# A change to a kernel

A Trainium2 kernel in raw Bass. Each change is traced through the code before it is run; then its result is given, and at the end why.

## The inputs

From the reference program:

~~~python
D_MODEL = 1024
BATCH = 1
SEQ = 1024
DEPTH = 1
CHUNK = 64
D_POOL = D_MODEL // 2
POOL_WINDOWS = (2, 4, 8, 16)
POOL_GROUPS = len(POOL_WINDOWS)
POOL_GC = D_POOL // POOL_GROUPS
D_MLSTM = D_MODEL // 2
N_HEADS = 4
HEAD_DIM = D_MLSTM // N_HEADS
CONV_K = 4
N_GROUPS = 4
EXPERTS_PER_GROUP = 8
N_EXPERTS = N_GROUPS * EXPERTS_PER_GROUP
TOP_K = 2
D_EXPERT = D_MODEL // 2
MOE_BLOCK = 128
EPS = 1e-6
SPLIT_SIZES = (D_POOL, D_MLSTM, D_MLSTM, D_MLSTM, D_MLSTM, N_HEADS, N_HEADS, D_MODEL, D_MODEL)
N_IN = sum(SPLIT_SIZES)
DEPTH_2 = 2
D_INNER = 2 * D_MODEL
N_BRANCH = 4
BRANCH_W = D_INNER // N_BRANCH
HGRN_HEADS = 4
RET_HEADS = 4
RET_DECAY_EXP0 = 5.0
ROPE_BASE = 10000.0
SSM_HEAD_DIM = 64
SSM_HEADS = BRANCH_W // SSM_HEAD_DIM
SSM_GROUPS = 2
SSM_STATE = 128
SSM_CONV = 4
SSM_CONV_CH = BRANCH_W + 2 * SSM_GROUPS * SSM_STATE
SSM_DT_MIN = 0.001
SSM_DT_MAX = 0.1
GLA_HEADS = 4
GLA_KEY_W = BRANCH_W // 2
GLA_LOWRANK = 16
GLA_GATE_TEMP = 16.0
def setup_inputs(seed=0):
    out = dict(first_inputs(seed))
    for name, value in second_inputs(seed + 1).items():
        if name != "x":
            out[name + "_2"] = value
    return out
def setup_inputs(seed=0):
    import zlib
    import numpy as np
    out = dict(_drawn_inputs(seed))
    spreads = {}
    factors = {'b_rg': 8.0, 'ssm_a_log_2': 3.661, 'ssm_d_2': 8.0, 'ssm_norm_g_2': 2.908}
    for name, (base, spread) in spreads.items():
        noise = np.random.default_rng([zlib.crc32(name.encode()), seed]).standard_normal(out[name].shape)
        drawn = base * np.exp(spread * noise) if base else spread * noise
        out[name] = jnp.asarray(drawn.astype(out[name].dtype))
    for name, factor in factors.items():
        out[name] = (out[name] * factor).astype(out[name].dtype)
    return out
~~~

## The kernel

This version passes the check below. Parts that the changes do not touch are left out, as marked.

~~~python
from contextlib import ExitStack
import numpy as np
import concourse.bass as bass
from concourse import mybir
F32 = mybir.dt.float32
F32R = mybir.dt.float32r
I32 = mybir.dt.int32
U32 = mybir.dt.uint32
ALU = mybir.AluOpType
ACT = mybir.ActivationFunctionType
AX = mybir.AxisListType.X
EPS = 1e-6
# ... lines 13 to 24 left out
SHARED = {
# ... lines 26 to 33 left out
    "route_sums": "warm first_scale_mm hT_turn logit_mm scale_mm rank_mm tab_mm",
# ... lines 35 to 51 left out
    "expert_steps": "xT_lo we_lo hid hT2 picks yl folded",
# ... lines 53 to 64 left out
    def at(self, signal, *key):
        if self.dry:
            return None, 1
        return self.sem[HOME.get(signal, signal)], self.place[(signal,) + key]
# ... lines 69 to 116 left out
def build(nc, d, out):
    ctx = ExitStack()
    with ctx:
# ... lines 120 to 153 left out
        up, at = marks.up, marks.at
# ... lines 155 to 170 left out
        def brief(*key, end):
            banks.take(*key)
            banks.give(key, end)
# ... lines 174 to 387 left out
        def moe_plan():
# ... lines 389 to 394 left out
            brief("warm", 0, end=("warm", 0))
# ... lines 396 to 400 left out
            brief("warm", 1, end=("warm", 1))
            brief("table", end=("tab_gate",))
            brief("warm", 2, end=("warm", 2))
# ... lines 404 to 426 left out
                        rounds.take("wg", 0, p)
                if j < FIRST:
                    brief("gate", j, end=("hid", j))
                    brief("up", j, end=("hid", j))
                    if j:
                        rounds.take(*part(j - 1, 4))
                    expert_given(j, 0)
                    expert_given(j, 1)
                    if j:
                        rounds.take(*part(j - 1, 5))
                    if j + 1 < FIRST:
                        rounds.take(*part(j + 1, 0))
                    expert_given(j, 2)
                    expert_given(j, 3)
                    if j + 1 < FIRST:
                        rounds.take(*part(j + 1, 1))
                        rounds.take(*part(j + 1, 2))
                    else:
                        rounds.take(*part(j, 4))
                        rounds.take(*part(j, 5))
                    wa.give(("xT", j, 0), ("gu_mm", j))
                    wa.give(("xT", j, 1), ("gu_mm", j))
                    wa.take("hid", j)
                if j == FIRST - 1:
                    wa.take("picks")
                if j:
                    brief("hT2", j - 1, end=("hT2", j - 1))
                if j + 1 < FIRST:
                    expert_start(j + 1)
                if j:
                    expert_given(j - 1, 4)
                if j + 1 < FIRST:
                    rounds.take(*part(j + 1, 3))
                if j:
                    expert_given(j - 1, 5)
                    expert_end(j - 1)
                loads()
            for k in range(8):
                brief("fold", k, 0, end=("folded", k, 0))
            brief("warm", 3, end=("warm", 3))
            early = dict(loose.free)
            fixed = dict(wa.free)
            for room, base in ((loose, 10), (rounds, 0)):
                for n, ends in room.free:
                    if n >= base:
                        fixed.update((pair_tile[room is rounds, n] + i, ends) for i in range(2))
            raws.free = [(i, early[i] + early[i + 1]) for i in range(2)]
            wss.free = [(i, early[3 + i]) for i in range(2)]
            loose.free = [(n, ends) for n, ends in loose.free if n > 4]
            for j in range(FIRST, NB):
                expert_start(j)
                for p in range(4):
                    loose.take("wg", j, p)
                for p in range(2):
                    loose.take("wd", j, p)
                for p in range(5):
                    rounds.take(*part(j, p))
                brief("gate", j, end=("hid", j))
                brief("up", j, end=("hid", j))
                for p in range(4):
                    expert_given(j, p)
                wa.give(("xT", j, 0), ("gu_mm", j))
                wa.give(("xT", j, 1), ("gu_mm", j))
                wa.take("hid", j)
                brief("hT2", j, end=("hT2", j))
                rounds.take(*part(j, 5))
                expert_given(j, 4)
                expert_given(j, 5)
                expert_end(j)
            wa.give(("r3",), ("yb", NB - 1, 1))
            for room, base in ((loose, 10), (rounds, 0)):
                for n, ends in room.free:
                    if n >= base:
                        for i in range(2):
                            wa.free.append((pair_tile[room is rounds, n] + i, ends))
            wss.free.append((2, dict(loose.free)[5]))
            stored = ((f"yb_out{NB % 2}", NB - 2), (f"yb_out{(NB - 1) % 2}", NB - 1))
            late = [i for i, ends in fixed.items() if {("yo_half", FIRST - 1), ("yo_mm", FIRST - 1)} & set(ends)]
            ready = [i for i in fixed if i not in late] + late
            for n in range(16):
# ... lines 507 to 512 stand in the diff
                wa.give(("ya", c, 1), ("ya_sum", c))
                wa.give(("ya", c, 0), ("yT_mm", c, 1))
                wa.take("sq", "mid", c)
                plan_turned_back(c)
            for c in range(4, 8):
                wa.give(("ya", c, 1), ("ya_sum", c))
            for c in range(4, 8):
                wa.give(("ya", c, 0), ("yT_mm", c, 1))
            banks.give(("rms", ("l", 0), 0), ("rms_ln", ("l", 0), 0))
            banks.take("rms", "mid", 0)
            for c in range(4):
                wa.give(("sq", "mid", c), ("sq_summed", "mid", c))
        def plan_second_half():
            for k in range(8):
                brief("fold", k, 1, end=("folded", k, 1))
            for key in (("picks",), ("yb", FIRST - 1), ("yl",)):
                wa.give(key, ("fold_mm", 7, 1))
            banks.take("rms", ("l", 0), 1)
            for c in range(4, 8):
                plan_turned_back(c)
                wa.take("sq", "mid", c)
            banks.give(("rms", ("l", 0), 1), ("rms_ln", ("l", 0), 1))
        pair_tile = {}
        def routing_room():
            wa.take("wrt")
            wa.take("R")
            order = {i: n for n, (i, _) in enumerate(wa.free)}
            chosen = set()
            for i in sorted((i for i in order if i + 1 in order), key=lambda i: max(order[i], order[i + 1])):
                if len(chosen) < 12 and not {i, i + 1} & chosen:
                    chosen |= {i, i + 1}
                    n = len(chosen) // 2 - 1
                    ends = dict(wa.free)
                    if n < 5:
                        rounds.free.append((n, ends[i] + ends[i + 1]))
                        pair_tile[True, n] = i
                        for k in range(2):
                            wa.take_piece(i + k, "rounded", n, k)
                    else:
                        pair_tile[False, 10] = i
                        for k in range(2):
                            wa.take_piece(i + k, "stg", 6 + k)
            for c in range(4):
                wa.take("stg", c)
                wa.give(("stg", c), (f"h2_out{c // 2}", c // 2 * 2 + 1))
            for nm in ("EH", "PL", "r3"):
                wa.take(nm)
            for c in (4, 5):
                wa.take_piece(wa.has["stg", c - 4], "stg", c)
                wa.give(("stg", c), ("h2_out2", 5))
            for n, nm in enumerate(("hot", "places")):
                wa.take_piece(wa.has["stg", 2 + n], nm, 0)
        def plan_row(c):
            for i in range(2):
                brief("hT", c, i, end=("stg", c, i))
        def loose_pieces():
            r, w = dict(raws.free), dict(wss.free)
            for n, ends in enumerate((r[0], r[0] + r[1], r[1], w[0], w[1], w[2])):
                loose.free.append((n, ends))
                piece_aps[n] = WR[:, n // 2, n % 2 * 2048:(n % 2 + 1) * 2048]
                rest_aps[n] = WRR[:, n // 2, n % 2 * 2048:(n % 2 + 1) * 2048]
            Hf = H[:, :, :].rearrange("p k t -> p (k t)")
            HHf = HH[:, :, :].rearrange("p k t -> p (k t)")
            for i in range(4):
                loose.free.append((6 + i, (("hT_turn", 3, 1),)))
                piece_aps[6 + i] = Hf[:, i * 2048:(i + 1) * 2048]
                rest_aps[6 + i] = HHf[:, i * 2048:(i + 1) * 2048]
            loose.free.append((10, (("h2_out3", 7),)))
            i = pair_tile[False, 10]
            piece_aps[10] = WA[:, i * 1024:(i + 2) * 1024]
            rest_aps[10] = WAR[:, i * 1024:(i + 2) * 1024]
        def expert_start(j):
            wa.take("xr", j)
            for i in range(2):
                brief("xT", j, i, end=("xT_lo", j, i))
            wa.give(("xr", j), ("xT_turn", j, 1))
            wa.take("xT", j, 0)
            wa.take("xT", j, 1)
        def part(j, p):
            return ("wg", j, p) if p < 4 else ("wd", j, p - 4)
# ... lines 593 to 801 left out
            start(0)
            a.wait_ge(*at("tab_gate"))
            for j in range(FIRST + 1):
                if 0 < j < FIRST:
                    scalar_expert_split(a, j - 1, 4)
                if 0 < j < FIRST:
                    turn(j - 1)
                if 0 < j < FIRST:
                    scalar_expert_split(a, j - 1, 5)
                if j + 1 < FIRST:
                    scalar_expert_split(a, j + 1, 0)
                if j == 0:
                    start(1)
                    for p in (1, 2):
                        scalar_expert_split(a, 1, p)
                if j < FIRST:
                    gate(j)
                if j == 0:
                    scalar_expert_split(a, 1, 3)
                elif j + 1 < FIRST:
                    start(j + 1)
                    for p in (1, 2, 3):
                        scalar_expert_split(a, j + 1, p)
                if j == FIRST - 1:
                    scalar_expert_split(a, j, 4)
                    turn(j)
                    scalar_expert_split(a, j, 5)
                if j:
                    close(j - 1)
            blocks = a.value_load(V["NBK"][0:1, 0:1], min_val=FIRST, max_val=NB)
            def block(j):
                if j == FIRST:
                    a.wait_ge(*at("zeroed"))
                start(j)
                for p in range(4):
                    scalar_expert_split(a, j, p)
                gate(j)
                turn(j)
                for p in (4, 5):
                    scalar_expert_split(a, j, p)
                close(j)
            extra_blocks(a, blocks, block, ["expert_acts", "yb_out0", "yb_out1"])
            for _, n in first_tiles(0):
                scalar_split(a, 0, n)
            for c in range(4):
                scalar_chunk_square(a, c)
            scalar_first_root(a, 0)
        def tensor_warm(t, place, times):
            free(t, banks, "warm", place)
            for _ in range(times):
                o = t.matmul(ps("warm", place), ones, CT[:, 0:512], start=True, stop=True)
            o.then_inc(*up("warm", place))
        def moe_tensor(t):
            V = views()
            tensor_scores(t, 6)
            tensor_square_sums(t, "ffn", 1)
            tensor_row(t, 0)
            tensor_scores(t, 7)
            tensor_row(t, 1)
            tensor_row_scale(t, 1)
            for c in (2, 3, 4):
                tensor_row(t, c)
            tensor_warm(t, 0, 4)
            b, OH = ps("rank"), V["EH"][:, 512:800]
            free(t, banks, "rank")
            t.wait_ge(*at("route", "OH"))
            t.wait_ge(*at("route", "none"))
            t.matmul(b[:, 0:288], strict, OH, start=True, stop=False)
            for j in range(8):
                n = 8 - j
                o = t.matmul(b[:, (j + 1) * 32:288].rearrange("p (c n) -> p c n", n=32), ones,
                             OH[:, j * 32:(j + 1) * 32].unsqueeze(1).broadcast_to([128, n, 32]), start=False, stop=j == 7)
            o.then_inc(*up("rank_mm"))
            for c in (5, 6, 7):
                tensor_row(t, c)
            tensor_warm(t, 1, 3)
            free(t, banks, "table")
            for k in range(2):
                t.wait_ge(*at("hot", k))
                for c in range(8):
# ... lines 882 to 888 stand in the diff
                    free(t, banks, "xT", j, i)
                    for q in range(4):
                        o = t.transpose(ps("xT", j, i)[:, q * 128:(q + 1) * 128],
                                        tl("xr", j)[:, (4 * i + q) * 128:(4 * i + q + 1) * 128], ident)
                    o.then_inc(*up("xT_turn", j, i))
            def hidden(j, between=None):
                hi, lo = (tl_rounded("xT", j, n) for n in range(2))
                free(t, banks, "gate", j)
                free(t, banks, "up", j)
                for k in range(8):
                    if k % 4 == 0:
                        t.wait_ge(*at("xT_lo", j, k // 4))
                    ks = slice(k * 128, (k + 1) * 128)
                    for n, nm in enumerate(("gate", "up")):
                        p = k // 4 * 2 + n
                        if k % 4 == 0:
                            t.wait_ge(*at("we_lo", j, p))
                        cs = slice(k % 4 * 512, (k % 4 + 1) * 512)
                        o = mm3(t, ps(nm, j), (hi[:, ks], lo[:, ks]), (rounded(j, p)[:, cs], rest_of(j, p)[:, cs]), k == 0, k == 7)
                    if k == 3:
                        o.then_inc(*up("gu_half", j))
                        if between is not None:
                            turn(between)
                        elif j == 0:
                            start(1)
                o.then_inc(*up("gu_mm", j))
            def turn(j):
                free(t, banks, "hT2", j)
                t.wait_ge(*at("hid", j))
                for q in range(4):
                    o = t.transpose(ps("hT2", j)[:, q * 128:(q + 1) * 128], tl("hid", j)[:, q * 128:(q + 1) * 128], ident)
                o.then_inc(*up("hT2_turn", j))
            def close(j, between=None):
                hi, lo = half(tl_rounded("hid", j), 1), half(tl_rounded("hid", j), 0)
                for i in range(2):
                    free(t, banks, "yo", j, i)
                t.wait_ge(*at("hT2", j))
                for k in range(4):
                    p = 4 + k // 2
                    if k % 2 == 0:
                        t.wait_ge(*at("we_lo", j, p))
                    ks = slice(k * 128, (k + 1) * 128)
                    for i in range(2):
                        cs = slice((k % 2 * 2 + i) * 512, (k % 2 * 2 + i + 1) * 512)
                        o = mm3(t, ps("yo", j, i), (hi[:, ks], lo[:, ks]), (rounded(j, p)[:, cs], rest_of(j, p)[:, cs]), k == 0, k == 3)
                    if k == 1:
                        o.then_inc(*up("yo_half", j))
                        if between is not None:
                            turn(between)
                o.then_inc(*up("yo_mm", j))
            start(0)
            for j in range(FIRST + 1):
                if j < FIRST:
                    hidden(j, j - 1 if j else None)
                if 0 < j < FIRST - 1:
                    start(j + 1)
                if j:
                    close(j - 1, j if j == FIRST - 1 else None)
            t.wait_ge(*at("picks"))
            tensor_fold(t, 0)
            tensor_warm(t, 3, 4)
            blocks = t.value_load(V["NBK"][0:1, 0:1], min_val=FIRST, max_val=NB)
            def block(j):
                start(j)
                hidden(j)
# ... lines 954 to 959 stand in the diff
                    tensor_gain_sum(t, c - 1)
            tensor_gain_sum(t, 3)
            for c in range(4):
                tensor_chunk_sum(t, c)
        def tensor_fold(t, i):
            picks = half(tl_rounded("picks"), i)
            for k0 in (0, 4):
                for k in range(k0, k0 + 4):
                    free(t, banks, "fold", k, i)
                    if i == 0 and k == k0:
                        t.wait_ge(*at("yb", FIRST - 1, k // 4))
                    t.matmul(ps("fold", k, i), tl_rounded("yb", FIRST - 1)[:, k * 128:(k + 1) * 128], picks, start=True, stop=False)
                if i == 0:
                    t.wait_ge(*at("yl", k0 // 4))
                for k in range(k0, k0 + 4):
                    t.matmul(ps("fold", k, i), tl_rounded("yl")[:, k * 128:(k + 1) * 128], picks, start=False, stop=True).then_inc(
                        *up("fold_mm", k, i))
        def vector_fold(v, i):
            for k in range(8):
                xs = X[:, k, token_half(i)]
                v.wait_ge(*at("fold_mm", k, i))
                v.tensor_tensor(xs, xs, ps("fold", k, i), ALU.add).then_inc(*up("folded", k, i))
            v.wait_ge(*at("folded", 7, i))
        def gsem(j):
            return f"gathered{j % 8}" if j < FIRST else f"gathered_block{j}"
        def moe_gpsimd(g):
            V = views()
            g.wait_ge(*at("tab_ix"))
            for n in range(4):
                g.wait_ge(*at(f"h2_out{n}", 2 * n + 1))
            def block(j):
                free(g, wa, "xr", j)
                if 8 <= j < FIRST:
                    g.wait_ge(*at(gsem(j - 8), "xr", j - 8))
                g.indirect_dma_start(out=tl("xr", j), out_offset=None, in_=h2d, in_offset=bass.IndirectOffsetOnAxis(
                    ap=V["TI"][:, j:j + 1].bitcast(U32), axis=0)).then_inc(*up(gsem(j), "xr", j, by=16))
            for j in range(FIRST):
                block(j)
            g.wait_ge(*at("n_blocks"))
            blocks = g.value_load(V["NBK"][0:1, 0:1], min_val=FIRST, max_val=NB)
            def extra(j):
                block(j)
                g.wait_ge(*at(f"yb_out{j % 2}", j))
            extra_blocks(g, blocks, extra, [])
            for j in (FIRST - 3, FIRST - 2):
                g.wait_ge(*at(f"yb_out{j % 2}", j))
            g.wait_ge(*at("zeroed"))
            g.wait_ge(*at("route", "rows"))
            for c in range(8):
                for k in range(2):
                    q = 2 * c + k
                    free(g, wa, "ya", c, k)
                    if q < 8:
                        g.wait_ge(*at(gsem(FIRST - 8 + q), "xr", FIRST - 8 + q))
                    else:
                        g.wait_ge(*at(f"gathered{q % 8}", "ya", c - 4, k))
                    g.indirect_dma_start(out=tl("ya", c, k), out_offset=None, in_=ybd, in_offset=bass.IndirectOffsetOnAxis(
                        ap=V["DI"][:, k * 8 + c:k * 8 + c + 1].bitcast(U32), axis=0)).then_inc(
                        *up(f"gathered{q % 8}", "ya", c, k, by=16))
        def moe_vector(v):
            V = views()
            gl, el, goh, es, far = (V[nm] for nm in ("gl", "el", "goh", "es", "far"))
            w = tl("wrt")
            blk = CT[:, C_BLK:C_BLK + 32]
            free(v, wa, "r3")
            v.tensor_scalar(far, blk, 31.0 * 128.0, None, ALU.subtract).then_inc(*up("route", "far"))
            free(v, wa, "EH")
            v.tensor_scalar(V["EH"][:, 768:800], blk, 0.0, None, ALU.mult).then_inc(*up("route", "none"))
            vector_expert_split(v, 0, 0)
            vector_expert_split(v, 0, 1)
            vector_row_scale(v, 1)
            v.wait_ge(*at("logit_mm"))
            v.wait_ge(*at("row_scale", 1))
            v.tensor_tensor(V["L"], ps("logit")[:, 0:288].rearrange("p (c n) -> p c n", n=36),
                            V["rcol"].unsqueeze(2).broadcast_to([128, 8, 36]), ALU.mult).then_inc(*up("route", "scaled"))
            v.wait_ge(*at("route", "scaled"))
            v.tensor_tensor(V["L"], V["L"], w[:, 288:324].unsqueeze(1).broadcast_to([128, 8, 36]), ALU.add).then_inc(*up("logits"))
            v.wait_ge(*at("logits"))
            def first_max(vals, n, mx, oh, ix, tag):
                io = iota[:, 0:n].unsqueeze(1).broadcast_to([128, 8, n])
# ... lines 1040 to 4325 left out
~~~

## The check

Each version is built for the chip and then run in the instruction-level simulator with its race detector on. The run must end, and the outputs must be finite and agree with the reference within bounds. A version can fail by a data race, a semaphore race, a deadlock, NaN or inf, wrong values, a read of memory that it has not written, or a refusal by the build. The simulator fills memory that was never written with NaN and refuses most reads of bytes that still belong to an earlier tile. The race detector takes semaphore waits and drains, with what follows from them, as order. Queue order serves between TensorE's matmuls and transposes, except in the row-tile case below; on another engine it does not order a compute instruction's write after an earlier compute instruction's read, whatever the distance. It also counts as data races, when nothing orders them, two engines on one PSUM bank and 32-partition quadrant, reads included; two matmuls from different row tiles of one tiling mode into one bank and quadrant; and two Pool instructions in which different Q7 cores both read or both write the same 16 partitions, the cores being counted from each operand's start partition. A wait on an engine's compute instruction covers its earlier compute instructions. Most reads of SBUF or PSUM bytes last written under another tensor's name are refused, padding included.

## Change 1, to the kernel above

~~~diff
--- before.py
+++ after.py
@@ -507,6 +507,7 @@
                 wa.take_piece(ready[n], "ya", n // 2, n % 2)
                 wa.was["ya", n // 2, n % 2] = fixed[ready[n]]
             wa.free = [(i, ends + stored) for i, ends in wa.free]
+            brief("warm", 4, end=("warm", 4))
             wa.take("r", ("l", 0))
             banks.take("rms", ("l", 0), 0)
             for c in range(4):
@@ -882,7 +883,7 @@
                     o = t.matmul(ps("table")[:, 0:96], c8(tl("hot", k))[:, c, :], tl("places", k)[:, c * 96:(c + 1) * 96],
                                  start=(k, c) == (0, 0), stop=(k, c) == (1, 7))
                 o.then_inc(*up("tab_mm", k))
-            tensor_warm(t, 2, 6)
+            tensor_warm(t, 2, 8)
             def start(j):
                 t.wait_ge(*at(gsem(j), "xr", j))
                 for i in range(2):
@@ -954,6 +955,7 @@
                 turn(j)
                 close(j)
             extra_blocks(t, blocks, block, ["expert_sums"])
+            tensor_warm(t, 4, 4)
             for c in range(4):
                 tensor_turned_back(t, c)
                 if c:
~~~

### Trace

1. The hunks, in order.
   - Plan: `brief("warm", 4, end=("warm", 4))` goes after the `ya` pieces are planned and before `wa.take("r", ("l", 0))` and `banks.take("rms", ("l", 0), 0)`. It touches the PSUM bank list only.
   - `tensor_warm(t, 2, 6)` becomes `tensor_warm(t, 2, 8)`: two more matmuls into the bank of `("warm", 2)`.
   - `tensor_warm(t, 4, 4)` comes after `extra_blocks(t, blocks, block, ["expert_sums"])`: four matmuls into the bank of `("warm", 4)` and one increment of `warm`, whose home is `route_sums`.

2. Warm 2. The loop runs `t.matmul(ps("warm", place), ones, CT[:, 0:512], start=True, stop=True)` eight times instead of six. `o.then_inc(*up("warm", place))` stands outside the loop, so there is still one increment. Does it move a count? No, the increment count does not depend on `times`. All eight write the same full-width output with `start=True`, on one row tile. The Trainium skill's tensor engine page says matmuls start and complete in program order, so the increment on the eighth covers the first seven.

3. Warm 4, operand legality. The output is one bank of up to 512 fp32 columns, and the operands are `ones` and `CT[:, 0:512]`, both in SBUF. Who writes these bytes, and are they still there? Warm 3, after `tensor_fold(t, 0)`, reads the same two operands, and the vector code takes `blk` from `CT[:, C_BLK:C_BLK + 32]`. Between warm 3 and warm 4 the tensor program holds only the optional blocks. Their planned tiles are `xr`, `xT`, `hid`, `yb` in `wa` and pieces in `loose` and `rounds`, whose named storage is WR, WRR, H, HH, WA, WAR. None of the printed destinations is CT. The allocation of `ones` is left out, but no planned piece names it either.

4. Is a name missing? The plan creates the key `("warm", 4)` through `brief`, and `tensor_warm` looks up the same key in `free`, `ps` and `up`. The place of the increment comes from the dry pass (`if self.dry: return None, 1`), which runs the same code. The key is new: the printed keys were 0, 1, 2, 3. No duplicate appears.

5. Does an optional block upset `route_sums`? A skipped block has its counts for `expert_sums` handled by `extra_blocks`; its list does not hold `route_sums`. Warm 4 stands outside `block`, so it runs exactly once whether zero or all extra blocks run. The block signals that tensor raises are `xT_turn`, `gu_half`, `gu_mm`, `hT2_turn`, `yo_half`, `yo_mm`. None is in the printed `route_sums` list, so the value after warm 4 is the value after warm 3 plus one, save any straight-line signals. The signals of that list are matmuls and transposes of one engine, in order, so a wait cannot be met by another increment.

6. Who held the bank before, and is that holder finished? `free(t, banks, "warm", 4)` waits for the end recorded by the previous holder. In the plan that holder is at latest block NB - 1. Can such a wait hang when the block is skipped? Scalar passes `["expert_acts", "yb_out0", "yb_out1"]` to `extra_blocks`, tensor its own list. The vector call is left out. The next bank takers, `rms` and the turned-back banks, already waited on ends from the same set of blocks, with seven briefs or halves per block over eight banks. The same compensation serves them, so warm 4 needs no new kind of end.

7. Does the shifted rotation invert an order? Before, `rms ("l", 0), 0` took the front bank; now warm 4 takes it, returns it at the back, and `rms` takes the next. If the list is first in, first out, every later taker sees the same queue turned by one. Later gives and takes keep their relative distances. The one new end is `("warm", 4)`, met by a user that stands after warm 4 in the tensor program. Tensor runs `tensor_warm(t, 4, 4)` before `tensor_turned_back(t, 0)`, which matches the plan. No wait points forward. The body of the bank allocator is left out.

8. Bank conflict? A reader of the warm bank's earlier content is covered by `free`. Nobody reads the warm result. The next owner's first write is by tensor or follows `("warm", 4)`, set on the last matmul. Each later accumulation group opens anew, as in `k == 0` or `start=True`, so stale `has_written` bits from the warm matmuls are cleared by the next `start`; no other live group shares that bank, since each holder owns a whole bank.

9. Weighing. The extra matmuls of warm 2 are inert. The riskiest new access is the first warm 4 matmul into a bank last used by a possibly skipped block; `free(t, banks, "warm", place)` closes it, and `brief("warm", 4, end=("warm", 4))` standing ahead of `rms` passes the order on. No fault is found; the forecast is a pass, with the unseen allocator and vector compensation as residual risk.

Verdict before the run: it passes the check (chance of passing: 90 in 100).

### Result

The version failed with a data race.

~~~text
PsumBankConflict: PSUM bank conflict (core 0): PE WRITE(ps2) and the earlier DVE READ(ps2) both use PSUM bank 2, partitions 0-31, and nothing orders them: the earlier instruction is DVE instruction #950 and engine PE is only synchronized with DVE instructions through #949.
Prior Instruction I-3941 : DVE TensorTensor wait:S[expert_sums]>=226 out=[dt.float32@X_set+1024:[[8192, 128], [1, 512]]] in=[dt.float32@X_set+1024:[[8192, 128], [1, 512]], dt.float32@ps2_set:[[512, 128], [1, 512]]] op=AluOpType.add  update:S[expert_steps]++1
Current Instruction I-22437 :  PE Matmult wait:S[expert_acts]>=564 out=[dt.float32@ps2_set:[[512, 128], [1, 512]]] in=[dt.float32@CT_set:[[1020, 128], [1, 512]], dt.float32@CT_set+128:[[1020, 128], [1, 128]]] start_tensor_calc=True stop_tensor_calc=True tile_size=(128, 128) tile_position=(0, 0) 
~~~

## Trying a fix

The PE write is the first warm 4 matmul, reading `CT` and opening on ps2. The DVE read, #950, adds ps2 into `X` at offset 1024, so it is `("folded", 1, 0)`; PE knows DVE only through #949, likely `("folded", 0, 0)`. Step 6 trusted skipped-block compensation. The one printed wait, expert_acts>=564, is likely the planned end of an optional block's `yo`. Skipped, that block leaves only the count: its tensor part, whose `free` calls led back to the folds, never runs. The turned-back work needs later data; `tensor_warm(t, 4, 4)` needs none, which exposes the gap. A repair must order PE after the folds. Waiting on `("folded", 7, 0)` after `extra_blocks` covers all eight adds; each executed block already waits on `hT2` in `close`.

~~~diff
--- before.py
+++ after.py
@@ -956,4 +956,5 @@
                 close(j)
             extra_blocks(t, blocks, block, ["expert_sums"])
+            t.wait_ge(*at("folded", 7, 0))
             tensor_warm(t, 4, 4)
             for c in range(4):
~~~

`("folded", 7, 0)` is the last add of the first fold, so its wait covers #950 and the other first-half adds, whichever bank warm 4 receives. These adds need only `fold_mm`, raised earlier by tensor, and the plan puts them ahead of the optional blocks, so no circular wait is visible. No increment or bank place changes. The residual risk is the unseen vector order, its compensation of `expert_steps`, or another fault in the turned bank rotation. Chance of passing: 84 in 100.

The patched version passed the check.

The run confirms that the added wait orders warm 4 after the fold reads, with both hunks of extra matmuls kept; the patched version was not run on a chip. It cures the fault. It orders slightly more than needed: when all optional blocks are skipped, warm 4 can no longer overlap the later adds on other banks. That a `yo` held the bank, the vector order, and that `extra_blocks` makes up the counts of a skipped block were guesses at left-out lines. The printed code shows no second place to mend.

## Why change 1 failed

The rule is the check's, and the Trainium skill's PSUM page has it too: two engines on one bank and quadrant must be ordered, reads included. Before the change the first tensor work after the optional blocks was `tensor_turned_back(t, 0)`, which likely waits for vector results issued after the folds. On a chip the same overlap could raise `PSUM_COLLISION` and give the add wrong data; whether the timing would meet there is not known.

The trace in hindsight. Step 6 went wrong. It asked whether the wait on a skipped block could hang, and closed with "The same compensation serves them, so warm 4 needs no new kind of end." Making up a count satisfies the wait but by itself does not carry the order that the skipped block's own waits gave. The body of `extra_blocks` is left out; the message shows that the first warm 4 matmul, with its wait on `expert_acts`, is not ordered after the add. Steps 8 and 9 repeat this by letting `free` close the access.

The printed code showed the gap: `brief("fold", k, 0, end=("folded", k, 0))` precedes the planned blocks, and between warm 3 and warm 4 the tensor program has no straight-line wait for a fold. Step 6 also credited the safety of the later bank takers to the compensation, where it likely came from their data.

To carry over. When an instruction is added after optional blocks, trace the path on which they are all skipped: a made-up semaphore count meets the wait but need not order the instruction after the bank's last user before the blocks. Where it does not, that order must come from another wait, direct or through another engine.
